# Two-layer decoder with differential attention, windowed pooling and mixture of experts

A Trainium2 kernel in raw Bass, and a series of changes to it. Each change is traced through the code, then its result is given.

Each of the two layers projects 400 rows, runs differential attention for prompt and decode tokens beside windowed pooling, normalises, and sends the rows through 16 experts in rounds of 128 slots per expert. Five engine programs run side by side and are ordered only by counting semaphores. Attention is a software pipeline of `STEPS` steps: the PE fills PSUM banks 4 and 5 alternately with small tasks listed in `TASKS`, and the scalar or vector engine empties each one, counted by `task_ps`, `task_act` and `task_dve`. Cached keys and values pass through four `ckv` buffers in `M`, each with its own `ckv_in` semaphore. After routing, every layer runs one expert round and then, when `more` is above zero, further rounds in a loop bounded by a register.

## The inputs

The reference program's inputs, by name, type and shape:

~~~text
x_prompt: float32 [1, 256, 1024]
x_sample: float32 [8, 16, 1024]
cache_k: float32 [2, 8, 128, 4, 128]
cache_v: float32 [2, 8, 128, 4, 128]
state_pool: float32 [2, 8, 15, 512]
meta_tokens: float32 [16, 1024]
ln_in_g: float32 [1024]
ln_in_b: float32 [1024]
w_in: float32 [2, 1024, 2048]
lambda_qk: float32 [2, 4, 64]
subln_w: float32 [2, 128]
w_pool: float32 [2, 4, 128, 128]
pool_scale: float32 [2, 512]
w_out: float32 [2, 1024, 1024]
ln1_g: float32 [2, 1024]
ln1_b: float32 [2, 1024]
router_w: float32 [1024, 16]
router_b: float32 [16]
w_gate: float32 [2, 16, 1024, 512]
w_up: float32 [2, 16, 1024, 512]
w_down: float32 [2, 16, 512, 1024]
ln2_g: float32 [2, 1024]
ln2_b: float32 [2, 1024]
~~~

## The kernel

This version passes the check below. Parts that the changes do not touch are left out, as marked.

~~~python
from contextlib import ExitStack
import numpy as np
import concourse.bass as bass
from concourse import mybir
F32 = mybir.dt.float32
F32R = mybir.dt.float32r
I32 = mybir.dt.int32
U32 = mybir.dt.uint32
ALU = mybir.AluOpType
ACT = mybir.ActivationFunctionType
X = mybir.AxisListType.X
DEPTH, D, NMETA, SEQ, DB, DS, PAST = 2, 1024, 16, 256, 8, 16, 128
P = 128
KT = D // P
HEADS, HD = 4, 64
AW = HEADS * 2 * HD
NTOK = NMETA + SEQ + DB * DS
TC = [16, 144, 272, 0]
TN = [128, 128, 128, 16]
DEC = TC[2]
NE, NG, EPG = 16, 4, 4
DE = 512
ALPHA = float((2 * DEPTH) ** 0.25)
EPS = 1e-5
STATE = 15
WINDOWS = (2, 4, 8, 16)
SLOTS = 6
CH = 4096
SCALE = HD ** -0.5
NEG = -1e30
FAR = 4096.0
PAIRS = NE // 2
SUB = CH // 4
LAM_INIT = [0.8 - 0.6 * float(np.exp(-0.3 * l)) for l in range(DEPTH)]
SLOPES = [2.0 ** (-8.0 * h / HEADS) for h in range(1, HEADS + 1)]
NORMS = 4
C_ID, C_LN, C_HALF, C_EARLY = 0, 128, 128 + 16 * NORMS, 130 + 16 * NORMS
C_TRI = C_EARLY
C_ONE, C_D1, C_D0, C_DD, C_DM = C_TRI + 128, C_TRI + 256, C_TRI + 528, C_TRI + 672, C_TRI + 928
C_IOTA = C_TRI + 1056
C_PG, C_ROW, C_POOL = (C_IOTA + n for n in (128, 132, 148))
C_SUB, C_SCALE, C_RW, C_RB, C_END = (C_POOL + n for n in (64, 66, 74, 202, 218))
def columns(v):
    return v.reshape(-1, P).T
def table(inputs):
    c = np.zeros((P, C_END), np.float32)
    norms = ((inputs["ln_in_g"], inputs["ln_in_b"]), (inputs["ln1_g"][0], inputs["ln1_b"][0]),
             (inputs["ln2_g"][0], inputs["ln2_b"][0]), (inputs["ln1_g"][1], inputs["ln1_b"][1]))
    for q, (g, b) in enumerate(norms):
        c[:, C_LN + 16 * q:C_LN + 16 * q + KT] = columns(np.asarray(g))
        c[:, C_LN + 16 * q + KT:C_LN + 16 * q + 2 * KT] = columns(np.asarray(b))
    c[:, C_SUB:C_SUB + DEPTH] = np.asarray(inputs["subln_w"]).T
    c[:, C_SCALE:C_SCALE + 4 * DEPTH] = columns(np.asarray(inputs["pool_scale"]))
    c[:, C_RW:C_RW + KT * NE] = np.asarray(inputs["router_w"]).reshape(KT, P, NE).transpose(1, 0, 2).reshape(P, KT * NE)
    c[:, C_RB:C_RB + NE] = np.asarray(inputs["router_b"])[None, :]
    i = np.arange(P)
    c[:, C_ID:C_ID + P] = np.eye(P)
    c[:, C_TRI:C_TRI + P] = i[:, None] < i[None, :]
    c[:, C_ONE:C_ONE + P] = 1.0
    kpos = np.arange(NMETA + SEQ)
    kch = np.where(kpos < NMETA, -1, (kpos - NMETA) // 64)
    def dist(qp, kp, seen):
        return np.where(seen, -np.abs(qp[:, None] - kp[None, :]), NEG).astype(np.float32)
    for col, first, n in ((C_D1, 128, 272), (C_D0, 0, 144)):
        qpos = NMETA + first + i
        c[:, col:col + n] = dist(qpos, kpos[:n], kch[None, :n] <= ((qpos - NMETA) // 64)[:, None])
    b, t = i // DS, i % DS
    c[:, C_DD:C_DD + P] = dist(PAST + t, np.arange(P), np.ones((P, P), bool))
    c[:, C_DD + P:C_DD + 2 * P] = dist(PAST + t, PAST + t, b[:, None] == b[None, :])
    m = np.arange(NMETA)
    for h in range(HEADS):
        for k in range(2):
            o = C_DM + (HEADS * k + h) * NMETA
            c[:NMETA, o:o + NMETA] = -np.abs(m[:, None] - m[None, :]) * SLOPES[h] / SCALE
    c[:, C_IOTA:C_IOTA + P] = i
    c[:, C_PG:C_PG + NG] = NG - np.arange(NG)
    for t in range(4):
        for k in range(2):
            c[:, C_ROW + 4 * t + 2 * k] = P * t + i - FAR
            c[:, C_ROW + 4 * t + 2 * k + 1] = P * t + i - FAR + NTOK * k
    for g, w in enumerate(WINDOWS):
        c[:, C_POOL + NMETA * g:C_POOL + NMETA * (g + 1)] = w / np.minimum(m + 1, w)
    c[:, C_HALF] = -0.5
    return c
def tiles_of(l):
    return range(4) if l + 1 < DEPTH else range(3)
UNITS = [(kind, h) for h in range(HEADS) for kind in ("frames1", "frames0")]
UNITS += [("decode", h) for h in range(HEADS)] + [("meta", 0)]
STEPS = len(UNITS) + 2
PROJ_AT = (0, 1, 2, 3, 4, 5, 6, 7)
BLOCK_AT = {j: n for n, j in enumerate(PROJ_AT)}
def transposed_tasks():
    out = [("state", 0, "act")]
    for j in range(STEPS):
        if j < 8:
            out.append(("past", j, "dve"))
            if j < 4:
                out.append(("k", j, "act"))
        if j - 1 in BLOCK_AT:
            out.append(("vu", BLOCK_AT[j - 1], "act"))
        if j >= 2:
            out.append(("w", j - 2, "dve"))
    return out
TASKS = transposed_tasks()
TASK = {(kind, n): i for i, (kind, n, _) in enumerate(TASKS)}
N_TASK = len(TASKS)
N_ACT = sum(e == "act" for _, _, e in TASKS)
N_DVE = N_TASK - N_ACT
def emptied(l, i):
    e = TASKS[i][2]
    n = sum(x[2] == e for x in TASKS[:i + 1])
    return e, l * (N_ACT if e == "act" else N_DVE) + n
def program(nc, t, o):
    ctx = ExitStack()
    with ctx:
        start = {}
        def sb(name, shape, dt=F32):
            out = ctx.enter_context(nc.sbuf_tensor(name, shape, dt))
            start[name] = nc.sbuf_base - 4 * int(np.prod(shape[1:]))
            return out
        def rounded(name, base, first, n):
            return nc.alloc_sbuf_tensor_at(name, [P, n], F32R, offset=start[base] + 4 * first)
        def sem(name):
            return ctx.enter_context(nc.semaphore(name))
        PS = ctx.enter_context(nc.psum_tensor("PS", [P, 8, 512], F32))
        ring = sb("ring", [P, SLOTS, CH])
        H = sb("H", [P, 4, D])
        FT = sb("FT", [P, KT, NTOK])
        QK = sb("QK", [P, 2 * HEADS * NTOK])
        CT = sb("CT", [P, C_END - 0])
        M = sb("M", [P, 7216])
        N = sb("N", [P, 5608])
        DD = sb("DD", [P, 4 * NTOK])
        qz = sb("qz", [P, HEADS, DB, 2, DS])
        wpool = sb("wpool", [P, 4, P])
        cols = sb("cols", [P, DEPTH])
# ... lines 137 to 140 left out
        more_rounds = sb("more_rounds", [1, 1], I32)
        ident, tri, ones = (CT[:, c:c + P] for c in (C_ID, C_TRI, C_ONE))
        qT, kT = (QK[:, HEADS * NTOK * i:HEADS * NTOK * (i + 1)].rearrange("p (h n) -> p h n", h=HEADS)
                  for i in range(2))
        ckv = [M[:, 512 * i:512 * i + 512] for i in range(4)]
        D4 = DD[:, :].rearrange("p (g n) -> p g n", g=4)
        kout = M[:, 2048:2560].rearrange("p (t e) -> p t e", t=4)
        OT = M[:, 2560:4160].rearrange("p (h n) -> p h n", h=HEADS)
        uout = M[:, 4160:4416].rearrange("p (t e) -> p t e", t=2)
        V = M[:, 4416:6464].rearrange("p (t n) -> p t n", t=4)
        Wt = M[:, 6464:6736]
        stT = M[:, 6736:7216].rearrange("p (g n) -> p g n", g=4)
        pr = [N[:, 544 * i:544 * i + 544].rearrange("p (m n) -> p m n", m=2) for i in range(2)]
        WT = [N[:, 1088 + 384 * i:1472 + 384 * i].rearrange("p (k q) -> p k q", k=3) for i in range(2)]
        ST = N[:, 1856:2880].rearrange("p (h m q) -> p h m q", h=HEADS, m=2)
        WTp = N[:, 3392:3904].rearrange("p (h q) -> p h q", h=HEADS)
        EXT = STATE + NMETA + SEQ
        EW = EXT + DB * (STATE + DS)
        ue, wa, wb = (N[:, 3904 + EW * i:3904 + EW * (i + 1)] for i in range(3))
        spin, vT = wa[:, 0:512], wb[:, 0:NTOK]
        small = N[:, 5512:5608]
        hot = [N[:, 1300 + 512 * k:1812 + 512 * k].rearrange("p (t s) -> p t s", t=4) for k in range(2)]
        vals = N[:, 2324:2580].rearrange("p (t k n) -> p t k n", t=4, k=2)
        place = N[:, 2580:2588].rearrange("p (t k) -> p t k", t=4)
        mask = N[:, 2588:2652].rearrange("p (t e) -> p t e", t=4)
# ... lines 166 to 191 left out
        xs = nc.dram_tensor("xs", (NTOK, D), F32, kind="Internal").ap()
        ys = nc.dram_tensor("ys", (2 * NTOK, D), F32, kind="Internal").ap()
        us = nc.dram_tensor("us", (DEPTH, DB, DS, AW), F32, kind="Internal").ap()
# ... lines 195 to 233 left out
        def dense_use(l, rb):
            return l + PAIRS * rb
        def round_use(l, rb, r):
            return l + 1 + PAIRS * (rb + r)
        def quarter(s, j):
            c = s * CH + j * SUB
            return ring[:, s, j * SUB:(j + 1) * SUB], w_lo[:, c:c + SUB]
        def z_of(q):
            return Z1 if q in LN1 else Z2
        def order(q):
            return tuple(tiles_of((q - 1) // 2)) if q else (0, 1, 2, 3)
        def ln_count(q, n):
            return sum(len(order(p)) for p in range(q)) + n + 1
        LN1 = [1, 3]
        LN2 = [2, 4]
        @block.sync
        def _(sp):
            def load(s, view):
                n = view.shape[-1]
                sp.dma_start(ring[:, s, :].rearrange("p (k n) -> p k n", n=n), view).then_inc(landed[s], 16)
            def expert(w, l, e):
                return w[l, bass.ds(e, 1), :, :].rearrange("o (k p) n -> p (o k) n", p=P)
            def load_up(l, e, s, E, dense):
                for n, (w, was) in enumerate((("w_gate", dense[0]), ("w_up", dense[1]))):
# ... lines 258 to 290 left out
            for l in range(DEPTH):
# ... lines 292 to 305 left out
                R = more + 1
# ... lines 307 to 311 left out
        def _(pe):
            def chunk(s, use):
                pe.wait_ge(landed[s], 16 * (use + 1))
# ... lines 315 to 355 left out
            def totals(l):
                tiles = order(LN1[l])
                pe.wait_ge(res_done, 4 * l + len(tiles))
                for n, j in enumerate(tiles):
                    mm = pe.matmul(PS[:, 6 * (len(tiles) % 2), 0:NE], ones[0:TN[j], :], mask[0:TN[j], j, :],
                                   start=(n == 0), stop=(n == len(tiles) - 1))
                mm.then_inc(total_ps, 1)
            def index_part(l, n, bank):
                tiles = order(LN1[l])
                j = tiles[n]
                for k in range(2):
                    mm = pe.matmul(PS[:, bank, 0:2 * NE], hot[k][0:TN[j], j, :], vals[0:TN[j], j, k, :],
                                   start=(n == 0 and k == 0), stop=(n == len(tiles) - 1 and k == 1))
                return mm
            def task_bank(l, i):
                if i >= 2:
                    e, n = emptied(l, i - 2)
                    pe.wait_ge(task_act if e == "act" else task_dve, n)
                return 4 + i % 2
            def proj(l, m, use):
                s = m // 4
                if m % 4 == 0:
                    chunk(s, use)
                if m >= 2:
                    pe.wait_ge(proj_sb, 16 * l + m - 1)
                w = ring[:, s, :].rearrange("p (k n) -> p k n", k=KT)
                for k in range(KT):
                    mm = pe.matmul(PS[:, m % 2, 0:NTOK], w[:, k, (m % 4) * P:(m % 4 + 1) * P], FT[:, k, :],
                                   start=(k == 0), stop=(k == KT - 1))
                mm.then_inc(proj_ps, 1)
# ... lines 386 to 404 left out
            def w_blocks(l, i):
# ... lines 406 to 417 left out
                else:
                    for g in range(HEADS):
                        mm = pe.transpose(PS[0:NMETA, bank, g * NMETA:(g + 1) * NMETA],
                                          Wt[0:NMETA, g * NMETA:(g + 1) * NMETA], ident[0:NMETA, 0:NMETA])
                mm.then_inc(task_ps, 1)
            def av(l, i):
                kind, h = UNITS[i]
                e, n = emptied(l, TASK["w", i])
                pe.wait_ge(task_dve, n)
                wt = WT[i % 2]
                hs = slice(h * P, (h + 1) * P)
                if kind in ("frames1", "frames0"):
                    _, n = emptied(l, TASK["vu", h])
                    pe.wait_ge(task_act, n)
                    if i >= 2:
                        pe.wait_ge(ot_sb, 10 * l + i - 1)
                    nb = 2 if kind == "frames1" else 1
                    out = PS[:, 6 + i % 2, 0:P]
                    for k in range(nb):
                        pe.matmul(out, V[:, k, hs], wt[:, k, :], start=(k == 0), stop=False)
                    mm = pe.matmul(out, V[0:NMETA, 3, hs], wt[0:NMETA, nb, :], start=False, stop=True)
                    mm.then_inc(av_ps, 1)
                elif kind == "decode":
                    if h == 0:
                        pe.wait_ge(proj_sb, 16 * l + 15)
                    pe.matmul(PS[:, 0, hs], V[:, 2, hs], wt[:, 1, :], start=(h == 0), stop=False,
                              skip_group_check=True)
                else:
                    pe.wait_ge(proj_sb, 16 * l + 16)
                    wm = wt[0:NMETA, 0, 0:HEADS * NMETA].rearrange("p (g q) -> p g q", g=HEADS)
                    for g in range(HEADS):
                        mm = pe.matmul(PS[:, 1, g * NMETA:(g + 1) * NMETA], V[0:NMETA, 3, g * P:(g + 1) * P],
                                       wm[:, g, :], start=True, stop=True)
                    mm.then_inc(av_ps, 1)
            def attention(l, use):
                for m in range(8):
                    proj(l, m, use)
                n = TASK["state", 0]
                bank = task_bank(l, n) if n >= 2 else 4
                pe.wait_ge(state_in, 16 * (l + 1))
                for g in range(4):
                    mm = pe.transpose(PS[:, bank, g * 120:(g + 1) * 120], spin[0:120, g * P:(g + 1) * P],
                                      ident[0:120, 0:120])
                mm.then_inc(task_ps, 1)
                pe.wait_ge(proj_sb, 16 * l + 8)
                for j in range(STEPS):
                    if j in BLOCK_AT:
                        proj(l, 8 + BLOCK_AT[j], use)
                    if 3 <= j < 8:
                        av(l, j - 3)
                    if j < 8:
                        bank = task_bank(l, TASK["past", j])
                        pe.wait_ge(ckv_in[j % 4], 16 * (4 * l + j // 4 + 1))
                        if j == 0:
                            pe.wait_ge(qz_done, l + 1)
                        for h in range(HEADS):
                            mm = pe.matmul(PS[:, bank, h * 32:(h + 1) * 32], ckv[j % 4][:, h * P:(h + 1) * P],
                                           qz[:, h, j, :, :].rearrange("p m t -> p (m t)"), start=True, stop=True)
                        mm.then_inc(task_ps, 1)
                        if j < 4:
                            bank = task_bank(l, TASK["k", j])
                            for x in range(4):
                                mm = pe.transpose(PS[0:TN[x], bank, x * P:(x + 1) * P],
                                                  kT[:, j, TC[x]:TC[x] + TN[x]], ident)
                            mm.then_inc(task_ps, 1)
                    if j - 1 in BLOCK_AT:
                        n = BLOCK_AT[j - 1]
                        bank = task_bank(l, TASK["vu", n])
                        pe.wait_ge(proj_sb, 16 * l + 9 + n)
                        tiles = range(4) if n < 4 else (1, 2)
                        src = vT if n < 4 else D4[:, n - 4, :]
                        for y, x in enumerate(tiles):
                            mm = pe.transpose(PS[0:TN[x], bank, y * P:(y + 1) * P], src[:, TC[x]:TC[x] + TN[x]],
                                              ident)
                        mm.then_inc(task_ps, 1)
                    if j < len(UNITS):
                        if UNITS[j][0] == "decode":
                            pe.wait_ge(task_dve, emptied(l, TASK["past", 7])[1])
                        scores(l, j)
                    if j >= 8:
# ... lines 498 to 501 left out
                def cached_values(streams):
                    for b in streams:
                        pe.wait_ge(ckv_in[b % 4], 16 * (4 * l + 2 + b // 4 + 1))
                        for h in range(HEADS):
                            c = h * P + b * DS
                            mm = pe.matmul(PS[:, 0, c:c + DS], ckv[b % 4][:, h * P:(h + 1) * P],
                                           WTp[:, h, b * DS:(b + 1) * DS], start=False, stop=(b == DB - 1 and h == 3),
                                           skip_group_check=True)
                        mm.then_inc(cv_used, 1)
                cached_values(range(4))
                for g in range(4):
# ... lines 513 to 525 left out
                for h in range(HEADS):
# ... lines 527 to 529 left out
                    if h == 2:
                        pe.wait_ge(task_dve, (l + 1) * N_DVE)
                        pe.wait_ge(task_act, (l + 1) * N_ACT)
                    pe.matmul(PS[:, 2 + h, 0:NTOK], ones, FT[:, h, :], start=True, stop=True).then_inc(ss_ps, 1)
# ... lines 534 to 559 left out
            def route(l):
# ... lines 561 to 569 left out
                pe.wait_ge(hot_done, 4 * l + last + 1)
                index_part(l, last, 5).then_inc(idx_ps, 1)
            def moe_round(l, rb, r):
                base = round_use(l, rb, r)
                def turn_x(i, par):
                    E = 16 * (rb + r) + 2 * i + par
# ... lines 576 to 582 left out
                def up(i, par, first):
                    E = 16 * (rb + r) + 2 * i + par
# ... lines 585 to 603 left out
                def turn_hid(i, par, first):
                    E = 16 * (rb + r) + 2 * i + par
# ... lines 606 to 611 left out
                def down(i, par, first):
                    E = 16 * (rb + r) + 2 * i + par
# ... lines 614 to 642 left out
                pair(0, True, False)
                with pe.Fori(1, PAIRS - 1) as i:
                    pair(i, False, False)
                pair(PAIRS - 1, False, True)
# ... lines 647 to 651 left out
            for l in range(DEPTH):
# ... lines 653 to 657 left out
                    pe.wait_ge(hx_act, 4 * LN2[l - 1] + j + 1 if l else j + 1)
                use = dense_use(l, rb)
                attention(l, use)
                out_proj(l, use)
                route(l)
                moe_round(l, rb, 0)
                pe.wait_ge(routed, l + 1)
                more = pe.value_load(more_rounds[0:1, 0:1], min_val=0, max_val=3)
                R = more + 1
                with pe.If(more > 0):
                    with pe.Fori(1, R) as r:
                        pe.wait_ge(idx_in, rb + r - l)
                        for n in range(len(order(LN1[l]))):
                            mm = index_part(l, n, 7)
                        mm.then_inc(idx_ps, 1)
                        moe_round(l, rb, r)
                rb = rb + R
        @block.vector
        def _(dve):
            steps = [0]
            def did(ins):
                steps[0] += 1
                ins.then_inc(dve_step, 1)
                return steps[0]
            def after(n):
                dve.wait_ge(dve_step, n)
            def then(ins):
                after(did(ins))
# ... lines 686 to 693 left out
            def ln_z(q, n):
                j = order(q)[n]
                rows = TN[j]
                st = stats[0:rows, j, :]
# ... lines 698 to 716 left out
            def turned_h(q, n):
                j = order(q)[n]
                bank = 2 if q in LN1 else 2 + 2 * (n % 2)
                dve.wait_ge(hx_ps, 8 * q + 2 * n + 1)
                if q == 0 and n == 0:
                    dve.wait_ge(early_in, 16)
                for k in range(4):
                    c = C_LN + 16 * q + k
                    last = dve.tensor_scalar(FT[:, k, TC[j]:TC[j] + TN[j]], PS[:, bank, k * P:k * P + TN[j]],
                                             CT[:, c:c + 1], CT[:, c + KT:c + KT + 1], ALU.mult, ALU.add)
                last.then_inc(hx_dve, 1)
            def front(l, i):
                kind, h = UNITS[i]
                x = pr[i % 2]
                dve.wait_ge(score_ps, 13 * l + i + 1)
                if i >= 2:
                    dve.wait_ge(dve_step, w_read[i - 2])
                sm = small[:, 12 * (i % 4):12 * (i % 4) + 12]
                if kind == "meta":
                    xm = x[0:NMETA].rearrange("p m n -> p (m n)")[:, 0:128].rearrange("p (g n) -> p g n", g=8)
                    mx = small[0:NMETA, 48:56]
                    then(dve.tensor_tensor(xm.rearrange("p (m h) n -> p m (h n)", m=2), PS[0:NMETA, 2:4, 0:64],
                                           CT[0:NMETA, C_DM:C_DM + 128].rearrange("p (m n) -> p m n", m=2), ALU.add))
                    then(dve.tensor_reduce(mx, xm, X, ALU.max))
                    dve.tensor_tensor(xm, xm, mx.unsqueeze(2).broadcast_to([NMETA, 8, NMETA]),
                                      ALU.subtract).then_inc(score_max, 1)
                    return
                col, n = {"frames1": (C_D1, 272), "frames0": (C_D0, 144), "decode": (C_DD, 256)}[kind]
                then(dve.scalar_tensor_tensor(x[:, :, 0:n], CT[:, col:col + n].unsqueeze(1).broadcast_to([P, 2, n]),
                                              SLOPES[h] / SCALE, PS[:, 2:4, 0:n], ALU.mult, ALU.add))
                then(dve.tensor_reduce(sm[:, 0:2], x[:, :, 0:n], X, ALU.max))
                dve.tensor_scalar(sm[:, 2:4], sm[:, 0:2], -SCALE, None, ALU.mult).then_inc(score_max, 1)
            def back(l, i):
# ... lines 750 to 752 left out
                if i >= 1:
                    dve.wait_ge(task_ps, l * N_TASK + TASK["w", i - 1] + 1)
                sm = small[:, 12 * (i % 4):12 * (i % 4) + 12]
                if kind == "meta":
# ... lines 757 to 764 left out
                    w_read[i] = did(dve.tensor_tensor(
                        Wt[0:NMETA, 0:64].rearrange("p (h n) -> p h n", h=HEADS), xm[:, 0:4, :], xm[:, 4:8, :],
                        ALU.add))
                else:
# ... lines 769 to 772 left out
                    after(c)
                    w_read[i] = did(dve.scalar_tensor_tensor(Wt[:, 0:n], x[:, 1, 0:n], sm[:, 8:9], Wt[:, 0:n],
                                                             ALU.mult, ALU.add))
                after(w_read[i])
                dve.sem_inc(w_done, 1)
            def task(l, kind, n):
                i = TASK[kind, n]
                bank = 4 + i % 2
                dve.wait_ge(task_ps, l * N_TASK + i + 1)
                if kind == "past":
                    dve.tensor_copy(ST[:, :, :, n * DS:(n + 1) * DS],
                                    PS[:, bank, 0:128].rearrange("p (h m t) -> p h m t", h=HEADS, m=2)
                                    ).then_inc(task_dve, 1)
                else:
                    what, h = UNITS[n]
                    wt = WT[n % 2]
                    if what in ("frames1", "frames0"):
                        nb = 2 if what == "frames1" else 1
                        dve.tensor_copy(wt[:, 0:nb, :], PS[:, bank, 0:nb * P].rearrange("p (k q) -> p k q", k=nb))
                        dve.tensor_copy(wt[0:NMETA, nb, :], PS[0:NMETA, bank, nb * P:(nb + 1) * P]
                                        ).then_inc(task_dve, 1)
                    elif what == "decode":
                        dve.tensor_copy(WTp[:, h, :], PS[:, bank, 0:P])
                        dve.tensor_copy(wt[:, 1, :], PS[:, bank, P:2 * P]).then_inc(task_dve, 1)
                    else:
                        dve.tensor_copy(wt[0:NMETA, 0, 0:64], PS[0:NMETA, bank, 0:64]).then_inc(task_dve, 1)
            def choose(l, n):
                j = order(LN1[l])[n]
                p = slice(0, TN[j])
                e = ex[n % 2][p]
# ... lines 803 to 852 left out
            def index(rb, r, bank):
                dve.wait_ge(idx_ps, rb + r + 1)
                dve.tensor_scalar(idx[:, :, :], PS[:, bank, 0:2 * NE].rearrange("p (k e) -> p k e", k=2), FAR, None,
                                  ALU.add).then_inc(idx_ready, 1)
            def count_rounds(l):
# ... lines 858 to 864 left out
                dve.tensor_copy(more_rounds[:, :], many[0:1, 3:4]).then_inc(routed, 1)
            def reseat(l, rb, r):
                dve.wait_ge(round_closed, rb + r)
                for j in order(LN1[l]):
# ... lines 869 to 872 left out
                for j in order(LN1[l]):
                    p = slice(0, TN[j])
                    for k in range(2):
                        last = dve.tensor_scalar(hot[k][p, j, :], CT[p, C_IOTA:C_IOTA + P], place[p, j, k:k + 1], None,
                                                 ALU.is_equal)
                last.then_inc(idx_in, 1)
                index(rb, r, 7)
            def moe_round(l, rb, r):
                def turned(i, par):
                    E = 16 * (rb + r) + 2 * i + par
# ... lines 883 to 886 left out
                def split_up(i, par, n, js):
                    E = 16 * (rb + r) + 2 * i + par
# ... lines 889 to 892 left out
                def split_down(i, par, js):
                    E = 16 * (rb + r) + 2 * i + par
# ... lines 895 to 899 left out
                def gated(i, par):
                    E = 16 * (rb + r) + 2 * i + par
# ... lines 902 to 904 left out
                def hid_turned(i, par):
                    E = 16 * (rb + r) + 2 * i + par
# ... lines 907 to 966 left out
            rb = 0
            for l in range(DEPTH):
                dve.wait_ge(proj_sb, 16 * l + 4)
                for m in range(2):
                    last = dve.tensor_copy(qz[64 * m:64 * m + 64, :, :, m, :],
                                           qT[64 * m:64 * m + 64, :, DEC:NTOK].rearrange("p h (b t) -> p h b t", b=DB))
                last.then_inc(qz_done, 1)
                for j in range(STEPS):
                    if j < 8:
                        task(l, "past", j)
                    if j < len(UNITS):
                        front(l, j)
                    if j >= 2:
                        task(l, "w", j - 2)
                    if 1 <= j <= len(UNITS):
                        back(l, j - 1)
                for h in range(HEADS):
                    rs = pr[h % 2].rearrange("p m n -> p (m n)")[:, 0:NTOK]
                    dve.wait_ge(rms_done, 4 * l + h + 1)
                    then(dve.reciprocal(rs, rs))
                    dve.scalar_tensor_tensor(FT[:, h, :], OT[:, h, :], cols[:, l:l + 1], rs, ALU.mult,
                                             ALU.mult).then_inc(mix_done, 1)
                q = LN1[l]
                tiles = order(q)
                for n, j in enumerate(tiles):
                    rows = TN[j]
# ... lines 993 to 1003 left out
                    ln_h_gain(q, n)
                    if n + 1 < len(tiles):
                        ln_h_shift(q, n)
                    if n >= 1:
                        seat(l, n - 1)
                    turned_h(q, n)
                    if n + 1 == len(tiles):
                        ln_h_shift(q, n)
                    choose(l, n)
                    if n + 1 < len(tiles):
                        share(l, n)
                seat(l, len(tiles) - 1)
                index(rb, 0, 5)
                count_rounds(l)
                share(l, len(tiles) - 1)
                moe_round(l, rb, 0)
                dve.wait_ge(routed, l + 1)
                more = dve.value_load(more_rounds[0:1, 0:1], min_val=0, max_val=3)
                R = more + 1
                with dve.If(more > 0):
                    with dve.Fori(1, R) as r:
                        reseat(l, rb, r)
                        moe_round(l, rb, r)
                rb = rb + R
                q = LN2[l]
                tiles = tiles_of(l)
                for j in tiles:
                    n = TN[j]
                    y = yb[j][0:n]
                    dve.wait_ge(y_scaled, 4 * l + j + 1)
                    then(dve.scalar_tensor_tensor(y[:, 0, :], y[:, 1, :], gates[0:n, j, 1:2], y[:, 0, :], ALU.mult,
                                                  ALU.add))
# ... lines 1036 to 1051 left out
                    for j in tiles:
                        ln_h_gain(q, j)
                        ln_h_shift(q, j)
        @block.scalar
        def _(act):
            def load_gb(q, g, b):
                for k, row in ((0, g), (1, b)):
                    act.dma_start(gb[:, k, :], row.partition_broadcast(P)).then_inc(gb_in, 16)
            def load_ckv(l, n):
                if n >= 12:
                    act.wait_ge(cv_used, 8 * l + n - 11)
                elif n >= 4:
                    act.wait_ge(task_ps, l * N_TASK + TASK["past", n - 4] + 1)
                src = t["cache_k"] if n < 8 else t["cache_v"]
                act.dma_start(ckv[n % 4], src[l, n % 8].rearrange("s h e -> s (h e)")).then_inc(ckv_in[n % 4], 16)
            def turned_h(q, n):
                j = order(q)[n]
                bank = 3 if q in LN1 else 3 + 2 * (n % 2)
                act.wait_ge(hx_ps, 8 * q + 2 * n + 2)
                for k in range(4, KT):
                    c = C_LN + 16 * q + k
                    last = act.activation(FT[:, k, TC[j]:TC[j] + TN[j]], PS[:, bank, (k - 4) * P:(k - 4) * P + TN[j]],
                                          ACT.Identity, bias=CT[:, c + KT:c + KT + 1], scale=CT[:, c:c + 1])
                last.then_inc(hx_act, 1)
# ... lines 1076 to 1079 left out
            def proj(l, m):
                act.wait_ge(proj_ps, 16 * l + m + 1)
                if m < 4:
                    dst = qT[:, m, :]
                elif m < 8:
                    dst = kT[:, m - 4, :]
                elif m < 12:
                    dst = vT
                    if m > 8:
                        act.wait_ge(task_ps, l * N_TASK + TASK["vu", m - 9] + 1)
                else:
                    dst = D4[:, m - 12, :]
                act.activation(dst, PS[:, m % 2, 0:NTOK], ACT.Copy).then_inc(proj_sb, 1)
            def task(l, kind, n):
                i = TASK[kind, n]
                bank = 4 + i % 2
                act.wait_ge(task_ps, l * N_TASK + i + 1)
                done = emptied(l, i)[1]
                if kind == "state":
                    act.activation(stT, PS[:, bank, 0:480].rearrange("p (g n) -> p g n", g=4),
                                   ACT.Copy).then_inc(task_act, 1)
                elif kind == "k" or n < 4:
                    dst = kout if kind == "k" else V[:, :, n * P:(n + 1) * P]
                    if kind == "k" and (n > 0):
                        act.wait_ge(k_out, 48 * (4 * l + n))
                    act.activation(dst[:, 0:3, :], PS[:, bank, 0:384].rearrange("p (t e) -> p t e", t=3), ACT.Copy)
                    act.activation(dst[0:NMETA, 3, :], PS[0:NMETA, bank, 384:512], ACT.Copy).then_inc(task_act, 1)
                    if kind == "k":
                        act.wait_ge(task_act, done)
                        act.dma_start(o["new_k_prompt"][l, 0, NMETA:, n, :].rearrange("(t p) e -> p t e", p=P),
                                      kout[:, 0:2, :]).then_inc(k_out, 16)
                        act.dma_start(o["new_k_sample"][l, :, :, n, :].rearrange("b t e -> (b t) e"),
                                      kout[:, 2, :]).then_inc(k_out, 16)
                        act.dma_start(o["new_k_prompt"][l, 0, 0:NMETA, n, :], kout[0:NMETA, 3, :]).then_inc(k_out, 16)
                    elif n == 3:
                        act.wait_ge(task_act, done)
                        act.dma_start(o["new_v_prompt"][l, 0, NMETA:].rearrange("(t p) h e -> p t (h e)", p=P),
                                      V[:, 0:2, :]).then_inc(v_out, 16)
                        act.dma_start(o["new_v_sample"][l].rearrange("b t h e -> (b t) (h e)"),
                                      V[:, 2, :]).then_inc(v_out, 16)
                        act.dma_start(o["new_v_prompt"][l, 0, 0:NMETA].rearrange("t h e -> t (h e)"),
                                      V[0:NMETA, 3, :]).then_inc(v_out, 16)
                else:
                    g = n - 4
                    if g > 0:
                        act.wait_ge(u_out, 32 * (4 * l + g))
                    act.activation(uout, PS[:, bank, 0:256].rearrange("p (t e) -> p t e", t=2),
                                   ACT.Copy).then_inc(task_act, 1)
                    act.wait_ge(task_act, done)
                    act.dma_start(o["new_pool_prompt"][l, 0, :, g * P:(g + 1) * P],
                                  uout[P - STATE:P, 0, :]).then_inc(u_out, 16)
                    act.dma_start(us[l, :, :, g * P:(g + 1) * P].rearrange("b t e -> (b t) e"),
                                  uout[:, 1, :]).then_inc(u_out, 16)
# ... lines 1133 to 1158 left out
            def moe_round(l, rb, r):
                base = round_use(l, rb, r)
                E0 = 16 * (rb + r)
                def turned(i, par):
                    E = E0 + 2 * i + par
# ... lines 1164 to 1166 left out
                def split_up(i, par, n, js):
                    E = E0 + 2 * i + par
# ... lines 1169 to 1178 left out
                def split_down(i, par, js, last=False):
                    E = E0 + 2 * i + par
# ... lines 1181 to 1188 left out
                def silu(i, par):
                    E = E0 + 2 * i + par
                    act.wait_ge(up_used, 8 * E + 4)
                    act.activation(hid, PS[:, 0, :], ACT.Silu).then_inc(silu_done, 1)
                def hid_turned(i, par):
                    E = E0 + 2 * i + par
                    act.wait_ge(ht_ps, E + 1)
                    act.activation(h_hi[:, :], PS[:, 4, :], ACT.Copy).then_inc(ht_hi, 1)
                def result(i, par):
                    E = E0 + 2 * i + par
# ... lines 1199 to 1243 left out
            for l in range(DEPTH):
# ... lines 1245 to 1269 left out
                for g in range(4):
                    act.wait_ge(pm_ps, 4 * l + g + 1)
                    act.activation(FT[:, 4 + g, :], PS[:, 6 + g % 2, 0:NTOK], ACT.Copy,
                                   scale=CT[:, C_SCALE + 4 * l + g:C_SCALE + 4 * l + g + 1]).then_inc(pm_sb, 1)
                act.wait_ge(cv_used, 8 * (l + 1))
                act.activation(OT[:, :, DEC:NTOK], PS[:, 0, :].rearrange("p (h q) -> p h q", h=HEADS),
                               ACT.Copy).then_inc(ot_sb, 1)
# ... lines 1277 to 1299 left out
                R = more + 1
# ... lines 1301 to 1323 left out
        def _(pool):
# ... lines 1325 to 1336 left out
            def pooling(l, g):
# ... lines 1338 to 1344 left out
                if g == 0:
                    pool.wait_ge(task_act, emptied(l, TASK["state", 0])[1])
                pool.tensor_copy(dec[:, :, 0:STATE], stT[:, g, :].rearrange("p (b n) -> p b n", b=DB))
                then(pool.tensor_copy(dec[:, :, STATE:STATE + DS],
# ... lines 1349 to 1358 left out
                then(pool.tensor_scalar(win[:, STATE:EW], win[:, STATE:EW], 1.0 / w, 0.0, ALU.mult, ALU.add))
                pool.wait_ge(task_ps, l * N_TASK + TASK["vu", 4 + g] + 1)
                then(pool.tensor_tensor(D4[:, g, 0:NMETA + SEQ], win[:, STATE:EXT], ue[:, STATE:EXT], ALU.subtract))
                pool.tensor_tensor(D4[:, g, DEC:NTOK].rearrange("p (b n) -> p b n", b=DB),
# ... lines 1363 to 1368 left out
            def rows_out(l, n):
                j = order(LN1[l])[n]
                pool.wait_ge(h_done, ln_count(LN1[l], n))
                pool.dma_start(xs[P * j:P * j + TN[j], :], H[0:TN[j], j, :]).then_inc(xs_out, 16)
            def moe_round(l, rb, r):
                E0 = 16 * (rb + r)
                pool.wait_ge(idx_ready, rb + r + 1)
                pool.sem_inc(pool_past_wait, 1)
                gather(0)
                gather(1)
                for e in (2, 3):
                    pool.wait_ge(xt_ps, E0 + e - 1)
                    pool.sem_inc(pool_past_wait, 1)
                    gather(e)
                for e in range(NE):
                    if e + 4 < NE:
                        pool.wait_ge(xt_ps, E0 + e + 3)
                        pool.sem_inc(pool_past_wait, 1)
                        gather(e + 4)
                    pool.wait_ge(o_sb, E0 + e + 1)
                    pool.sem_inc(pool_past_wait, 1)
                    pool.indirect_dma_start(ys, bass.IndirectOffsetOnAxis(ap=idx[:, 1, e:e + 1], axis=0), ob[e % 2],
                                            None, bounds_check=last_result, oob_is_err=False
                                            ).then_inc(scat[e % 2], 16)
                for par in range(2):
                    pool.wait_ge(scat[par], 16 * PAIRS * (rb + r + 1))
                pool.sem_inc(round_closed, 1)
# ... lines 1396 to 1400 left out
            for l in range(DEPTH):
                for g in range(4):
                    pooling(l, g)
                pool.wait_ge(cv_used, 8 * (l + 1))
                pool.memset(M[:, 0:2048], 0.0).then_inc(xg_zero, 1)
                tiles = order(LN1[l])
                for n in range(len(tiles)):
                    ln_power(LN1[l], n)
                    if n >= 1:
                        rows_out(l, n - 1)
                rows_out(l, len(tiles) - 1)
                pool.wait_ge(xg_zero, l + 1)
                pool.wait_ge(xs_out, 64 * l + 16 * len(tiles_of(l)))
                moe_round(l, rb, 0)
                pool.wait_ge(routed, l + 1)
                more = pool.value_load(more_rounds[0:1, 0:1], min_val=0, max_val=3)
                R = more + 1
                with pool.If(more > 0):
                    with pool.Fori(1, R) as r:
                        moe_round(l, rb, r)
                rb = rb + R
                q = LN2[l]
                tiles = tiles_of(l)
                for j in tiles:
                    ln_power(q, j)
                    if l + 1 == DEPTH:
                        dst = o["y_prompt"][0, P * j:P * (j + 1), :] if j < 2 else o["y_sample"].rearrange(
                            "b t n -> (b t) n")
                        pool.wait_ge(h_done, ln_count(q, j))
                        pool.dma_start(dst, H[:, j, :]).then_inc(y_out, 16)
            pool.wait_ge(y_out, 48)
_INS = ["x_prompt", "x_sample", "cache_k", "cache_v", "state_pool", "meta_tokens", "ln_in_g", "ln_in_b", "w_in",
        "lambda_qk", "w_pool", "w_out", "ln1_g", "ln1_b", "w_gate", "w_up", "w_down", "ln2_g", "ln2_b"]
_OUTS = [("y_prompt", (1, SEQ, D)), ("y_sample", (DB, DS, D)),
         ("new_k_prompt", (DEPTH, 1, NMETA + SEQ, HEADS, 2 * HD)), ("new_v_prompt", (DEPTH, 1, NMETA + SEQ, HEADS, 2 * HD)),
         ("new_pool_prompt", (DEPTH, 1, STATE, AW)),
         ("new_k_sample", (DEPTH, DB, DS, HEADS, 2 * HD)), ("new_v_sample", (DEPTH, DB, DS, HEADS, 2 * HD)),
         ("new_pool_sample", (DEPTH, DB, STATE, AW))]
def kernel(**inputs):
    import concourse.bacc as _bacc
    from concourse.bass_utils import run_bass_kernel_spmd as _run
    nc = _bacc.Bacc("TRN2", target_bir_lowering=False, num_devices=1)
    arrays, t, o = {}, {}, {}
    for name in _INS:
        arrays[f"in_{name}"] = np.ascontiguousarray(inputs[name])
    arrays["in_table"] = table(inputs)
    arrays["in_cache_k"] = np.ascontiguousarray(np.asarray(inputs["cache_k"]).transpose(0, 1, 4, 3, 2))
    for name in _INS + ["table"]:
        a = arrays[f"in_{name}"]
        t[name] = nc.dram_tensor(f"in_{name}", a.shape, mybir.dt.from_np(a.dtype), kind="ExternalInput").ap()
    for name, shape in _OUTS:
        o[name] = nc.dram_tensor(f"out_{name}", shape, F32, kind="ExternalOutput").ap()
    program(nc, t, o)
    r = _run(nc, [arrays], core_ids=[0])
    return tuple(r.results[0][f"out_{name}"] for name, _ in _OUTS)
~~~

## The check

Each version is built for the chip and then run in the instruction-level simulator with its race detector on. The run must end, and the outputs must be finite and agree with the reference within bounds. A version can fail by a data race (a PSUM bank conflict among them), a semaphore race, a deadlock, NaN or inf, wrong values, a read of memory that it has not written, or a refusal by the build. The simulator fills memory that was never written with NaN and refuses most reads of bytes that still belong to an earlier tile.

## Change 1, to the kernel above

~~~diff
--- before.py
+++ after.py
@@ -93,7 +93,7 @@
     out = [("state", 0, "act")]
     for j in range(STEPS):
         if j < 8:
-            out.append(("past", j, "dve"))
+            out += [("cachek", j, "dve"), ("past", j, "dve")]
             if j < 4:
                 out.append(("k", j, "act"))
         if j - 1 in BLOCK_AT:
@@ -153,6 +153,7 @@
         pr = [N[:, 544 * i:544 * i + 544].rearrange("p (m n) -> p m n", m=2) for i in range(2)]
         WT = [N[:, 1088 + 384 * i:1472 + 384 * i].rearrange("p (k q) -> p k q", k=3) for i in range(2)]
         ST = N[:, 1856:2880].rearrange("p (h m q) -> p h m q", h=HEADS, m=2)
+        kct = N[:, 2880:3392].rearrange("p (h k) -> p h k", h=HEADS)
         WTp = N[:, 3392:3904].rearrange("p (h q) -> p h q", h=HEADS)
         EXT = STATE + NMETA + SEQ
         EW = EXT + DB * (STATE + DS)
@@ -241,6 +242,8 @@
         def z_of(q):
             return Z1 if q in LN1 else Z2
         def order(q):
+            if q in LN1:
+                return (3, 0, 1, 2) if q == LN1[0] else (0, 1, 2)
             return tuple(tiles_of((q - 1) // 2)) if q else (0, 1, 2, 3)
         def ln_count(q, n):
             return sum(len(order(p)) for p in range(q)) + n + 1
@@ -461,17 +464,23 @@
                 mm.then_inc(task_ps, 1)
                 pe.wait_ge(proj_sb, 16 * l + 8)
                 for j in range(STEPS):
+                    if j < 8:
+                        bank = task_bank(l, TASK["cachek", j])
+                        pe.wait_ge(ckv_in[j % 4], 16 * (4 * l + j // 4 + 1))
+                        for h in range(HEADS):
+                            mm = pe.transpose(PS[:, bank, h * P:(h + 1) * P], ckv[j % 4][:, h * P:(h + 1) * P], ident)
+                        mm.then_inc(task_ps, 1)
                     if j in BLOCK_AT:
                         proj(l, 8 + BLOCK_AT[j], use)
                     if 3 <= j < 8:
                         av(l, j - 3)
                     if j < 8:
                         bank = task_bank(l, TASK["past", j])
-                        pe.wait_ge(ckv_in[j % 4], 16 * (4 * l + j // 4 + 1))
+                        pe.wait_ge(task_dve, emptied(l, TASK["cachek", j])[1])
                         if j == 0:
                             pe.wait_ge(qz_done, l + 1)
                         for h in range(HEADS):
-                            mm = pe.matmul(PS[:, bank, h * 32:(h + 1) * 32], ckv[j % 4][:, h * P:(h + 1) * P],
+                            mm = pe.matmul(PS[:, bank, h * 32:(h + 1) * 32], kct[:, h, :],
                                            qz[:, h, j, :, :].rearrange("p m t -> p (m t)"), start=True, stop=True)
                         mm.then_inc(task_ps, 1)
                         if j < 4:
@@ -779,7 +788,9 @@
                 i = TASK[kind, n]
                 bank = 4 + i % 2
                 dve.wait_ge(task_ps, l * N_TASK + i + 1)
-                if kind == "past":
+                if kind == "cachek":
+                    dve.tensor_copy(kct.rearrange("p h k -> p (h k)"), PS[:, bank, :]).then_inc(task_dve, 1)
+                elif kind == "past":
                     dve.tensor_copy(ST[:, :, :, n * DS:(n + 1) * DS],
                                     PS[:, bank, 0:128].rearrange("p (h m t) -> p h m t", h=HEADS, m=2)
                                     ).then_inc(task_dve, 1)
@@ -973,6 +984,7 @@
                 last.then_inc(qz_done, 1)
                 for j in range(STEPS):
                     if j < 8:
+                        task(l, "cachek", j)
                         task(l, "past", j)
                     if j < len(UNITS):
                         front(l, j)
@@ -1058,10 +1070,13 @@
                 for k, row in ((0, g), (1, b)):
                     act.dma_start(gb[:, k, :], row.partition_broadcast(P)).then_inc(gb_in, 16)
             def load_ckv(l, n):
-                if n >= 12:
-                    act.wait_ge(cv_used, 8 * l + n - 11)
+                if n >= 8:
+                    if n < 12:
+                        act.wait_ge(task_ps, l * N_TASK + TASK["cachek", n - 4] + 1)
+                    else:
+                        act.wait_ge(cv_used, 8 * l + n - 11)
                 elif n >= 4:
-                    act.wait_ge(task_ps, l * N_TASK + TASK["past", n - 4] + 1)
+                    act.wait_ge(task_ps, l * N_TASK + TASK["cachek", n - 4] + 1)
                 src = t["cache_k"] if n < 8 else t["cache_v"]
                 act.dma_start(ckv[n % 4], src[l, n % 8].rearrange("s h e -> s (h e)")).then_inc(ckv_in[n % 4], 16)
             def turned_h(q, n):
@@ -1415,9 +1430,8 @@
                 pool.wait_ge(routed, l + 1)
                 more = pool.value_load(more_rounds[0:1, 0:1], min_val=0, max_val=3)
                 R = more + 1
-                with pool.If(more > 0):
-                    with pool.Fori(1, R) as r:
-                        moe_round(l, rb, r)
+                with pool.Fori(1, R) as r:
+                    moe_round(l, rb, r)
                 rb = rb + R
                 q = LN2[l]
                 tiles = tiles_of(l)
@@ -1444,7 +1458,6 @@
     for name in _INS:
         arrays[f"in_{name}"] = np.ascontiguousarray(inputs[name])
     arrays["in_table"] = table(inputs)
-    arrays["in_cache_k"] = np.ascontiguousarray(np.asarray(inputs["cache_k"]).transpose(0, 1, 4, 3, 2))
     for name in _INS + ["table"]:
         a = arrays[f"in_{name}"]
         t[name] = nc.dram_tensor(f"in_{name}", a.shape, mybir.dt.from_np(a.dtype), kind="ExternalInput").ap()
~~~

Cached keys are transposed on chip through `cachek` tasks into `kct` instead of on the host, the first `LN1` pass starts with tile 3, and `pool` loses the `If` around its extra-round loop. Two things are to be checked: whether `pool.Fori(1, R)` runs no `moe_round` when `more` is zero, and whether each `kct` copy waits until the earlier `past` matmuls have read the buffer.

In the kernel above the printed `Fori(1, R)` loops on `pe`, `dve` and `pool` each stand under `If(more > 0)`, which points to a loop that compares its bound after the body. 400 rows with two seats make 800 seats, on average 50 per expert against 128 slots a round, so the normal case is `more` = 0 and `R` = 1. Pool then enters `moe_round` once with `r` = 1.

In layer 0 `rb` is 0, so Pool waits for `idx_ready` at 2. `index(rb, 0, 5)` has added one; the `index` inside `reseat` is skipped by the `If` that `dve` keeps. The next increment belongs to layer 1. There the PE's `attention` starts behind `hx_act` at 9, raised by ACT's `turned_h` for norm 2 after `hx_ps` reaches 18. Pool's `ln_power(q, j)` for that norm stands behind the blocked loop, which closes the circle.

The `kct` copies are ordered: copy `j + 1` waits for a `task_ps` count beyond that of `past` `j`, and matmuls complete in program order.

Verdict: it deadlocks.

Result: the version deadlocked.

~~~text
DeadlockException: Deadlock detected!
simulate(): machine quiescent with 17 timeline(s) still parked — deadlock:
  core 0 I-10192: parked on SemWait { wait: SyncWait { sync_type: semaphore, id: 131, ant_name: Some("hx_ps"), wait_mode: sem_ge_imm, wait_value: Some(18), wait_reg: None }, receive_overhead_ns: 8 }
  core 0 I-10193: parked on DeviceAcquire { device: Engine { engine: Activation, component: WAIT_STAGE }, role: OTHER, parts: DeviceParts { mask: 65535, mode: 0 } }
  core 0 I-10194: parked on DeviceAcquire { device: Engine { engine: Activation, component: WAIT_STAGE }, role: OTHER, parts: DeviceParts { mask: 65535, mode: 0 } }
  core 0 I-10195: parked on DeviceAcquire { device: Engine { engine: Activation, component: WAIT_STAGE }, role: OTHER, parts: DeviceParts { mask: 65535, mode: 0 } }
[cut]
~~~

## Change 2, to the kernel above

~~~diff
--- before.py
+++ after.py
@@ -93,7 +93,7 @@
     out = [("state", 0, "act")]
     for j in range(STEPS):
         if j < 8:
-            out.append(("past", j, "dve"))
+            out += [("cachek", j, "dve"), ("past", j, "dve")]
             if j < 4:
                 out.append(("k", j, "act"))
         if j - 1 in BLOCK_AT:
@@ -153,6 +153,7 @@
         pr = [N[:, 544 * i:544 * i + 544].rearrange("p (m n) -> p m n", m=2) for i in range(2)]
         WT = [N[:, 1088 + 384 * i:1472 + 384 * i].rearrange("p (k q) -> p k q", k=3) for i in range(2)]
         ST = N[:, 1856:2880].rearrange("p (h m q) -> p h m q", h=HEADS, m=2)
+        kct = N[:, 2880:3392].rearrange("p (h k) -> p h k", h=HEADS)
         WTp = N[:, 3392:3904].rearrange("p (h q) -> p h q", h=HEADS)
         EXT = STATE + NMETA + SEQ
         EW = EXT + DB * (STATE + DS)
@@ -241,6 +242,8 @@
         def z_of(q):
             return Z1 if q in LN1 else Z2
         def order(q):
+            if q in LN1:
+                return (3, 0, 1, 2) if q == LN1[0] else (0, 1, 2)
             return tuple(tiles_of((q - 1) // 2)) if q else (0, 1, 2, 3)
         def ln_count(q, n):
             return sum(len(order(p)) for p in range(q)) + n + 1
@@ -461,17 +464,23 @@
                 mm.then_inc(task_ps, 1)
                 pe.wait_ge(proj_sb, 16 * l + 8)
                 for j in range(STEPS):
+                    if j < 8:
+                        bank = task_bank(l, TASK["cachek", j])
+                        pe.wait_ge(ckv_in[j % 4], 16 * (4 * l + j // 4 + 1))
+                        for h in range(HEADS):
+                            mm = pe.transpose(PS[:, bank, h * P:(h + 1) * P], ckv[j % 4][:, h * P:(h + 1) * P], ident)
+                        mm.then_inc(task_ps, 1)
                     if j in BLOCK_AT:
                         proj(l, 8 + BLOCK_AT[j], use)
                     if 3 <= j < 8:
                         av(l, j - 3)
                     if j < 8:
                         bank = task_bank(l, TASK["past", j])
-                        pe.wait_ge(ckv_in[j % 4], 16 * (4 * l + j // 4 + 1))
+                        pe.wait_ge(task_dve, emptied(l, TASK["cachek", j])[1])
                         if j == 0:
                             pe.wait_ge(qz_done, l + 1)
                         for h in range(HEADS):
-                            mm = pe.matmul(PS[:, bank, h * 32:(h + 1) * 32], ckv[j % 4][:, h * P:(h + 1) * P],
+                            mm = pe.matmul(PS[:, bank, h * 32:(h + 1) * 32], kct[:, h, :],
                                            qz[:, h, j, :, :].rearrange("p m t -> p (m t)"), start=True, stop=True)
                         mm.then_inc(task_ps, 1)
                         if j < 4:
@@ -779,7 +788,9 @@
                 i = TASK[kind, n]
                 bank = 4 + i % 2
                 dve.wait_ge(task_ps, l * N_TASK + i + 1)
-                if kind == "past":
+                if kind == "cachek":
+                    dve.tensor_copy(kct.rearrange("p h k -> p (h k)"), PS[:, bank, :]).then_inc(task_dve, 1)
+                elif kind == "past":
                     dve.tensor_copy(ST[:, :, :, n * DS:(n + 1) * DS],
                                     PS[:, bank, 0:128].rearrange("p (h m t) -> p h m t", h=HEADS, m=2)
                                     ).then_inc(task_dve, 1)
@@ -973,6 +984,7 @@
                 last.then_inc(qz_done, 1)
                 for j in range(STEPS):
                     if j < 8:
+                        task(l, "cachek", j)
                         task(l, "past", j)
                     if j < len(UNITS):
                         front(l, j)
@@ -1058,10 +1070,13 @@
                 for k, row in ((0, g), (1, b)):
                     act.dma_start(gb[:, k, :], row.partition_broadcast(P)).then_inc(gb_in, 16)
             def load_ckv(l, n):
-                if n >= 12:
-                    act.wait_ge(cv_used, 8 * l + n - 11)
+                if n >= 8:
+                    if n < 12:
+                        act.wait_ge(task_ps, l * N_TASK + TASK["cachek", n - 4] + 1)
+                    else:
+                        act.wait_ge(cv_used, 8 * l + n - 11)
                 elif n >= 4:
-                    act.wait_ge(task_ps, l * N_TASK + TASK["past", n - 4] + 1)
+                    act.wait_ge(task_ps, l * N_TASK + TASK["cachek", n - 4] + 1)
                 src = t["cache_k"] if n < 8 else t["cache_v"]
                 act.dma_start(ckv[n % 4], src[l, n % 8].rearrange("s h e -> s (h e)")).then_inc(ckv_in[n % 4], 16)
             def turned_h(q, n):
@@ -1444,7 +1459,6 @@
     for name in _INS:
         arrays[f"in_{name}"] = np.ascontiguousarray(inputs[name])
     arrays["in_table"] = table(inputs)
-    arrays["in_cache_k"] = np.ascontiguousarray(np.asarray(inputs["cache_k"]).transpose(0, 1, 4, 3, 2))
     for name in _INS + ["table"]:
         a = arrays[f"in_{name}"]
         t[name] = nc.dram_tensor(f"in_{name}", a.shape, mybir.dt.from_np(a.dtype), kind="ExternalInput").ap()
~~~

The host transpose of `cache_k` is replaced by `cachek` tasks that transpose each stream on the PE and copy it into `kct`, and the first `LN1` pass starts with tile 3. Two things are to be checked: whether single-buffered `kct` is rewritten only after the preceding `past` matmuls have read it, and whether `load_ckv` refills `ckv` only after its last reader.

In `TASKS` of one layer `state` is task 0, `cachek` 0 is 1, `past` 0 is 2 and `cachek` 1 is 4. The vector engine's copy for `cachek` 1 waits for `task_ps` at 5, while the last `past` 0 matmul raises it to 3. The Trainium skill's page "TensorE: Matmul & The Clock Gate" states that matmuls complete in program order, so every reader of `kct` is done before the rewrite. In the other direction `past` `j` waits for `task_dve` to count the `cachek` `j` copy. The transposes turn position rows into feature rows, which is what the sum against `qz` needs.

Keys in `ckv` are now read only by the `cachek` transposes. Loads 4 to 11 wait for `TASK["cachek", n - 4] + 1`, and stream `n - 4` sits in the same `ckv[n % 4]`. Loads 12 to 15 wait for `cv_used` at `8 * l + n - 11`: load 12 needs one increment, which `cached_values` gives after stream 0. Each of these refills follows the last read of its buffer.

Verdict: it passes the check.

Result: the version passed the check.

## Change 3, on top of change 2

~~~diff
--- before.py
+++ after.py
@@ -242,8 +242,6 @@
         def z_of(q):
             return Z1 if q in LN1 else Z2
         def order(q):
-            if q in LN1:
-                return (3, 0, 1, 2) if q == LN1[0] else (0, 1, 2)
             return tuple(tiles_of((q - 1) // 2)) if q else (0, 1, 2, 3)
         def ln_count(q, n):
             return sum(len(order(p)) for p in range(q)) + n + 1
~~~

The special case for `LN1` is removed from `order`, so the first `LN1` pass visits tiles 0, 1, 2, 3 instead of 3, 0, 1, 2. Two things are to be checked: whether all engines still pair the same position with the same tile in their `hx_ps`, `hx_act` and `h_done` counts, and whether `index_part` accumulates every tile correctly in the new order.

For `q` = 1, `order` now falls through to `tuple(tiles_of((q - 1) // 2))`, which is (0, 1, 2, 3); for `q` = 3 it is (0, 1, 2), as in the version it starts from. `dve`, `act` and `pool` all take `j` from `order(q)[n]` and count by `n`. In norm 1 the vector engine's `turned_h` waits for `hx_ps` at 9, 11, 13 and 15, ACT's at 10, 12, 14 and 16, and `rows_out` for `h_done` at 5 to 8. The number of tiles stays four, so every later count starts from the same base, and position and tile agree on each of these engines.

`index_part` sets `start` only at `n` = 0, `k` = 0, now on tile 0, and `stop` at `n` = 3, `k` = 1, on tile 3. All eight matmuls write columns 0 to 31 on 128 partitions, because `hot` has 128 slot columns; `TN[j]` sets only the contraction rows. Tile 3 therefore adds its 16 rows to the open group, and every tile is summed once.

Verdict: it passes the check.

Result: the version passed the check.

## Change 4, on top of change 3

~~~diff
--- before.py
+++ after.py
@@ -786,9 +786,7 @@
                 i = TASK[kind, n]
                 bank = 4 + i % 2
                 dve.wait_ge(task_ps, l * N_TASK + i + 1)
-                if kind == "cachek":
-                    dve.tensor_copy(kct.rearrange("p h k -> p (h k)"), PS[:, bank, :]).then_inc(task_dve, 1)
-                elif kind == "past":
+                if kind == "past":
                     dve.tensor_copy(ST[:, :, :, n * DS:(n + 1) * DS],
                                     PS[:, bank, 0:128].rearrange("p (h m t) -> p h m t", h=HEADS, m=2)
                                     ).then_inc(task_dve, 1)
~~~

The `cachek` branch is removed from the vector engine's `task`, while the calls with that kind and the PE's transposes remain. Two things are to be checked: whether `kct` is written before the `past` matmuls read it, and whether the code that a `cachek` call now reaches writes only buffers that are free at that point.

`kct` is `N[:, 2880:3392]`, lying between `ST`, which ends at 2880, and `WTp`, which starts at 3392. The version it starts from has one write to that name, the `tensor_copy` in the deleted branch. A `cachek` call now falls into the `else` branch, whose copies go to `WT[n % 2]`, inside columns 1088 to 1855, and still end in `.then_inc(task_dve, 1)`. The PE's wait on `emptied(l, TASK["cachek", j])[1]` is therefore satisfied by count. In layer 0, step 0, the first `past` matmul then takes `kct[:, 0, :]` as its stationary operand from words of `N` that this attention pass has not filled.

The branch it falls into does no harm of its own. For `n` = 0 to 7 `UNITS[n]` is a frames unit, and the transposes have filled all 512 columns of the bank, of which it reads at most 384. At step `j`, from 4 on, the buffer `WT[j % 2]` was last read by `av(l, j - 4)`, issued before the `cachek` `j` transposes, and matmuls complete in order. The missing write to `kct` decides: the PE reads unwritten memory.

Verdict: it reads memory that it has not written, or goes out of bounds.

Result: the version read memory that it had not written, or went out of bounds.

~~~text
RuntimeError: Attempt to read data for sbuf tensor N (id: 12) accessed memory that's uninitialized
~~~

## Change 5, to the kernel above

~~~diff
--- before.py
+++ after.py
@@ -241,6 +241,8 @@
         def z_of(q):
             return Z1 if q in LN1 else Z2
         def order(q):
+            if q in LN1:
+                return (3, 0, 1, 2) if q == LN1[0] else (0, 1, 2)
             return tuple(tiles_of((q - 1) // 2)) if q else (0, 1, 2, 3)
         def ln_count(q, n):
             return sum(len(order(p)) for p in range(q)) + n + 1
~~~

The function `order` gains a case for `LN1`, so the first such pass visits tiles 3, 0, 1, 2 rather than 0, 1, 2, 3. Two things are to be checked: whether semaphore counts in `turned_h`, `rows_out` and `ln_count` follow position rather than tile number, and whether `totals` and `index_part` accumulate correctly when the 16-row tile opens the group.

The printed users that count per tile take the tile from `order(q)[n]` and the count from `n`. For norm 1, `ln_count(1, n)` is 5 to 8, so `rows_out` at position 0 waits for `h_done` at 5 and stores tile 3. `turned_h` waits for `hx_ps` at 9, 11, 13, 15 on `dve` and 10, 12, 14, 16 on `act`, and writes the columns `TC[j]` of the same tile. The tuple has four entries in both orders, so later totals stay equal. Norm 3 is (0, 1, 2) either way, and norm 2, which layer 1's PE counts by `j`, keeps its order.

`totals` waits until `res_done` covers all four tiles, then opens with `ones[0:TN[j], :]` at 16 rows. Those rows are only the contraction; the output is 128 partitions by 16 columns. The Trainium skill's page "PSUM — Partial Sum Buffer" states that the first matmul clears the written-bits of its bank over the quadrants it writes, here all four. The three later tiles add there. `index_part` likewise opens on 128 partitions by 32 columns, and its other seven matmuls add.

Verdict: it passes the check.

Result: the version passed the check.

## Change 6, on top of change 2

~~~diff
--- before.py
+++ after.py
@@ -1070,13 +1070,10 @@
                 for k, row in ((0, g), (1, b)):
                     act.dma_start(gb[:, k, :], row.partition_broadcast(P)).then_inc(gb_in, 16)
             def load_ckv(l, n):
-                if n >= 8:
-                    if n < 12:
-                        act.wait_ge(task_ps, l * N_TASK + TASK["cachek", n - 4] + 1)
-                    else:
-                        act.wait_ge(cv_used, 8 * l + n - 11)
+                if n >= 12:
+                    act.wait_ge(cv_used, 8 * l + n - 11)
                 elif n >= 4:
-                    act.wait_ge(task_ps, l * N_TASK + TASK["cachek", n - 4] + 1)
+                    act.wait_ge(task_ps, l * N_TASK + TASK["past", n - 4] + 1)
                 src = t["cache_k"] if n < 8 else t["cache_v"]
                 act.dma_start(ckv[n % 4], src[l, n % 8].rearrange("s h e -> s (h e)")).then_inc(ckv_in[n % 4], 16)
             def turned_h(q, n):
@@ -1459,6 +1456,7 @@
     for name in _INS:
         arrays[f"in_{name}"] = np.ascontiguousarray(inputs[name])
     arrays["in_table"] = table(inputs)
+    arrays["in_cache_k"] = np.ascontiguousarray(np.asarray(inputs["cache_k"]).transpose(0, 1, 4, 3, 2))
     for name in _INS + ["table"]:
         a = arrays[f"in_{name}"]
         t[name] = nc.dram_tensor(f"in_{name}", a.shape, mybir.dt.from_np(a.dtype), kind="ExternalInput").ap()
~~~

`load_ckv` again waits on `past` tasks for loads 4 to 11, and the host transpose of `cache_k` returns, while the on-chip `cachek` transposes stay. Two things are to be checked: whether `kct` holds keys in the layout that the `past` matmuls contract over, and whether the `past` wait in `load_ckv` protects `ckv` without blocking the PE.

The host array has axes layer, stream, feature, head, position. `load_ckv` puts the first axis of `src[l, n % 8]` on partitions, so `ckv` holds feature rows with `h * 128 + position` columns. The `cachek` transposes turn each 128 by 128 block, and `kct[:, h, :]` holds position rows and feature columns. A matmul sums over partitions, and `qz` has features there. Position `i` of the cached keys is multiplied with feature `i` of the query, and the rows of `ST` stand for features. `PAST` and `2 * HD` are both 128, so every shape fits and no wait is disturbed.

In `load_ckv`, `TASK["past", n - 4]` is one above `TASK["cachek", n - 4]`, whose transposes are the last key readers of that buffer, so the wait covers them. Stream `n - 4` depends on load `n - 4` and never on load `n`; the wait closes no circle with the PE.

The keys are turned twice. The cached scores of the decode rows are wrong, and with them the sample output and layer 1's sample keys, values and pool state.

Verdict: it gives wrong values.

Result: the version gave wrong values.

~~~text
output 0 (1, 256, 1024): relative error 8.140e-07 (under 2e-2 is asked for); farthest at (0, 192, 972): 0.7870537042617798 for 0.7870491743087769
output 1 (8, 16, 1024): relative error 2.400e-01 (under 2e-2 is asked for); farthest at (4, 0, 241): 0.34319669008255005 for 1.948461651802063
output 2 (2, 1, 272, 4, 128): relative error 6.009e-07 (under 2e-2 is asked for); farthest at (1, 0, 211, 3, 100): 3.2003512382507324 for 3.2003555297851562
output 3 (2, 1, 272, 4, 128): relative error 6.022e-07 (under 2e-2 is asked for); farthest at (1, 0, 241, 2, 127): -0.7085373997688293 for -0.7085350751876831
output 4 (2, 1, 15, 512): relative error 6.052e-07 (under 2e-2 is asked for); farthest at (1, 0, 3, 244): -2.1612114906311035 for -2.16121506690979
[cut]
~~~
